# A change to a kernel

A Trainium2 kernel in Tile for eight cores. Each change is traced through the code before it is run; then its result is given, and at the end why.

## The inputs

From the reference program:

~~~python
D_MODEL = 2048
BATCH = 1
SEQ = 256
DEPTH = 1
POOL_WINDOWS = (2, 4, 8, 16)
POOL_GROUPS = 4
POOL_GROUP_DIM = D_MODEL // 16
POOL_WIDTH = POOL_GROUPS * POOL_GROUP_DIM
SB_HEAD_DIM = 128
SB_HEADS = D_MODEL // 256
SB_WIDTH = SB_HEADS * SB_HEAD_DIM
SB_BLOCK = 128
GLA_HEADS = 4
GLA_DK = D_MODEL // 16
GLA_DV = D_MODEL // 16
GLA_KEY_WIDTH = GLA_HEADS * GLA_DK
GLA_WIDTH = GLA_HEADS * GLA_DV
GLA_RANK = 16
GLA_TAU = 16.0
GLA_CHUNK = 64
N_BRANCH = 3
D_FF = ((8 * D_MODEL // 3 + 255) // 256) * 256
RMS_EPS = 1e-6
IN_WIDTHS = (POOL_WIDTH, SB_WIDTH, SB_WIDTH, SB_WIDTH,
             GLA_KEY_WIDTH, GLA_KEY_WIDTH, GLA_WIDTH, GLA_WIDTH, GLA_RANK,
             N_BRANCH * D_MODEL)
IN_COLS = POOL_WIDTH + 3 * SB_WIDTH + 2 * GLA_KEY_WIDTH + 2 * GLA_WIDTH + GLA_RANK + N_BRANCH * D_MODEL
kernel_name = "hybrid_pool_stickbreak_gla_gated"
_first_inputs = setup_float32
_narrow_inputs = setup_float32
~~~

The reference program's inputs, by name, type and shape, before any split over the cores:

~~~text
x: bfloat16 [1, 256, 2048]
c: bfloat16 [1, 2048]
w_ada: bfloat16 [1, 2048, 12288]
b_ada: bfloat16 [1, 12288]
g_norm1: bfloat16 [1, 2048]
w_in: bfloat16 [1, 2048, 11792]
w_pool: bfloat16 [1, 4, 128, 128]
pool_scale: bfloat16 [1, 4, 128]
sb_q_gain: bfloat16 [1, 128]
sb_k_gain: bfloat16 [1, 128]
gla_w_a2: bfloat16 [1, 16, 512]
gla_b_a2: bfloat16 [1, 512]
gla_out_gain: bfloat16 [1, 128]
w_br_pool: bfloat16 [1, 512, 2048]
w_br_sb: bfloat16 [1, 1024, 2048]
w_br_gla: bfloat16 [1, 512, 2048]
w_out: bfloat16 [1, 2048, 2048]
g_norm2: bfloat16 [1, 2048]
w_ff_gate: bfloat16 [1, 2048, 5632]
w_ff_up: bfloat16 [1, 2048, 5632]
w_ff_down: bfloat16 [1, 5632, 2048]
~~~

## The kernel

This version passes the check below. Parts that the changes do not touch are left out, as marked.

~~~python
import numpy as np
import ml_dtypes
from concourse import mybir, bass
import concourse.replica_groups as rg
BF = mybir.dt.bfloat16
F32 = mybir.dt.float32
U8 = mybir.dt.uint8
AF = mybir.ActivationFunctionType
OP = mybir.AluOpType
P = 128
D = 2048
KT = 16
FF = 704
EPS = 1e-6
LEVELS = (64, 32, 16, 8, 4, 2, 1)
RSP = float(P ** -0.5)
def input_shard_spec():
    return {}
def _consts():
    j = np.arange(P)[:, None]
    i = np.arange(P)[None, :]
    lower = (j > i).astype(np.uint8)
# ... lines 23 to 46 left out
def kernel(tc, ins, outs):
# ... lines 48 to 61 left out
    def after(a, b):
        tc.add_manual_dep(a.ins, b.ins.name,
                          mybir.DependencyInfo(mybir.DependencyClass.Sync, mybir.DependencyReason.DATA), reason="order")
    def wload(dst, src, depth=3, gate=None):
        i_ = nc.sync.dma_start(out=dst, in_=src)
        if gate is not None:
            after(i_, gate)
        elif len(last) >= depth:
            after(i_, last[-depth])
        last.append(i_)
        return i_
    def kload(dst, src, parts=2, gate=None):
        v = src.rearrange("(k p) c -> p k c", p=P)
        n = dst.shape[1] // parts
        for h in range(parts):
            wload(dst[:, h * n:(h + 1) * n, :], v[:, h * n:(h + 1) * n, :], gate=gate if h == 0 else None)
    with tc.sbuf_pool(name="w", bufs=1) as wp, tc.sbuf_pool(name="s", bufs=1) as sp, \
            tc.psum_pool(name="ps", bufs=8) as pp:
        def ps(name, shape=None, dt=F32):
            return pp.tile(shape or [P, 512], dt, name=name, tag="p", bufs=8)
        def w8(name, n=256):
            return wp.tile([P, KT, n], BF, name=name, tag="w8", bufs=6)
        dmy = sp.tile([P, 1], F32, name="dmy")
        dmo = sp.tile([P, 1], F32, name="dmo")
        nc.vector.memset(dmy[:], 0.0)
        def preload(f):
            nc.scalar.activation(dmo[:], dmy[:], f)
        preload(AF.Tanh)
        stg = sp.tile([P, P], BF, name="stg")
        nc.vector.memset(stg[:], 0.0)
        cst8 = sp.tile([P, 4 * P], U8, name="cst8")
# ... lines 93 to 97 left out
        ones = sp.tile([P, P], BF, name="ones")
        nc.vector.memset(ones[:], 1.0)
        mhalf = sp.tile([P, 2], F32, name="mhalf")
# ... lines 101 to 111 left out
        wa_own = sp.tile([P, 2, 16], BF, name="wa_own")
# ... lines 113 to 116 left out
        for t in range(2):
            xt_ = sp.tile([P, D], BF, name=f"x{t}", tag=f"e{t}")
            wload(xt_[:], x[t * P:(t + 1) * P, :])
            xt.append(xt_)
        wada = {}
        def load_ada(j, parts=2):
            wada[j] = w8(f"wada{j}")
            kload(wada[j][:], w_ada[:, bass.ds(pid * 256 + j * D, 256)], parts)
# ... lines 125 to 132 left out
        mod = sp.tile([P, 12], F32, name="mod")
        m1f = sp.tile([P, 20], F32, name="m1")
        m1 = m1f[:].bitcast(BF)
        m1rf = sp.tile([P, 8, 20], F32, name="m1r")
        m1r = m1rf[:].bitcast(BF)
        g4 = sp.tile([P, 4, 256], BF, name="g4")
        sg = sp.tile([P, 256], BF, name="sg")
        qk = sp.tile([P, 2, 256], F32, name="qk")
        snd = sp.tile([P, 256], F32, name="snd", tag="k1", bufs=2)
        vn = sp.tile([P, 2, 256], BF, name="vn")
        snv = sp.tile([P, 256], BF, name="snv")
        ys = [sp.tile([P, 256], BF, name=f"ys{i}") for i in range(2)]
        yr = [sp.tile([P, 8, 256], BF, name=f"yr{i}") for i in range(2)]
        ms = [sp.tile([P, 2, P], BF, name=f"ms{t}") for t in range(2)]
        mr = [sp.tile([P, 8, 2, P], BF, name=f"mr{t}") for t in range(2)]
        XW = (129, 130)
        xsf = [sp.tile([P, XW[t]], F32, name=f"xs{t}") for t in range(2)]
        xs = [b[:].bitcast(BF) for b in xsf]
        xrf = [sp.tile([P, 8, XW[t]], F32, name=f"xr{t}") for t in range(2)]
        xr = [b[:].bitcast(BF) for b in xrf]
        os_ = [sp.tile([P, 256], BF, name=f"os{t}") for t in range(2)]
        or_ = [mr[t][:].rearrange("p r c f -> p r (c f)") for t in range(2)]
        fr = [yr[t][:].rearrange("p r f -> p (r f)").rearrange("p (c r f) -> p c r f", c=2, r=8) for t in range(2)]
        wblk = {}
        def load_blk(name, off, width=P):
            if width == 256:
                wblk[name] = w8(name)
                kload(wblk[name][:], w_in[:, bass.ds(off, width)])
            else:
                wblk[name] = wp.tile([P, KT, width], BF, name=f"w_{name}", tag="w4", bufs=6)
                kload(wblk[name][:], w_in[:, bass.ds(off, width)])
        wA = w8("wA", 272)
        wA_src = w_in[:, bass.ds(pid // 4 * 256 + (1 - hb * par) * (hb * 1024 + par * 512 + 3584), 256)].rearrange("(k p) c -> p k c", p=P)
        pmat = sp.tile([P, 384], BF, name="pmat")
        parc = sp.tile([P, 2], F32, name="parc")
        wa2 = sp.tile([16, P], BF, name="wa2")
        ba2 = sp.tile([1, P], BF, name="ba2")
        wpool = sp.tile([P, P], BF, name="wpool")
        nc.sync.dma_start(out=wa2[:], in_=ins["gla_w_a2"][0][:, bass.ds(pg * 128, 128)])
        nc.sync.dma_start(out=ba2[:], in_=ins["gla_b_a2"][:, bass.ds(pg * 128, 128)])
        nc.sync.dma_start(out=parc[:], in_=par_d[bass.ds(pid, 1)].rearrange("g s t -> (g s) t"))
        wload(wA[:, 0:8, 0:256], wA_src[:, 0:8])
        wload(wA[:, 8:10, 0:256], wA_src[:, 8:10])
# ... lines 176 to 180 left out
        wload(wblk["X"][:, 8:16], wX_src[:, 8:16])
        nc.sync.dma_start(out=wpool[:], in_=ins["w_pool"][0][bass.ds(pg, 1)].rearrange("g c d -> (g c) d"))
        nc.sync.dma_start(out=pmat[:], in_=pool_d[bass.ds(pg, 1)].rearrange("g s t -> (g s) t"))
        load_blk("C", pg * 128 + par * (pg * 128 - 2560) + 5120, 256)
        xo = sp.tile([P, 2, 256], BF, name="xo")
        for j in range(2):
            load_blk(f"G{j}", pid * 256 + (5648 + j * D), 256)
        ident = sp.tile([P, P], F32, name="ident")
        identb = sp.tile([P, P], BF, name="identb")
        nc.vector.tensor_copy(out=identb[:], in_=eye8)
        nc.vector.tensor_copy(out=ident[:], in_=eye8)
        col = sp.tile([P, 40], F32, name="col")
        th = sp.tile([P, KT], F32, name="th")
        hc = sp.tile([P, KT], F32, name="hc")
        cT = sp.tile([P, KT], BF, name="cT")
        qgs = sp.tile([P, 1], F32, name="qgs")
        BAD, G1, G2, QG, KG, PSC, OG = 16, 28, 30, 32, 33, 34, 35
        def small():
            pst = ps("pst", [P, P], BF)
            nc.tensor.transpose(pst[:], stg[:], identb[:])
            nc.vector.tensor_copy(out=col[:], in_=pst[:, 0:40])
            nc.scalar.activation(th[:], col[:, 0:16], AF.Tanh, scale=0.5)
            nc.vector.tensor_scalar(out=hc[:], in0=col[:, 0:16], scalar1=0.5, scalar2=None, op0=OP.mult)
            nc.vector.scalar_tensor_tensor(out=cT[:], in0=th[:], scalar=1.0, in1=hc[:], op0=OP.add, op1=OP.mult)
            nc.vector.tensor_scalar(out=qgs[:], in0=col[:, QG:QG + 1], scalar1=RSP, scalar2=None, op0=OP.mult)
        def rsqrt_mean(buf):
            nc.gpsimd.tensor_tensor(out=buf, in0=buf, in1=mhalf[:, 0:buf.shape[-1]], op=OP.pow)
        def ada(j, dst=None):
            pm = [ps(f"pm{c}") for c in range(2)]
            for k in range(KT):
                for c in range(2):
                    mm_ = nc.tensor.matmul(pm[c][:, 0:1], wada[j][:, k, c * P:(c + 1) * P], cT[:, k:k + 1],
                                     start=(k == 0), stop=(k == KT - 1))
            dst = mod[:, 2 * j:2 * j + 2] if dst is None else dst
            for c in range(2):
                i = BAD + 2 * j + c
                w_ = nc.vector.tensor_tensor(out=dst[:, c:c + 1], in0=pm[c][:, 0:1], in1=col[:, i:i + 1], op=OP.add)
            return mm_
        shared = [m1rf[:], g4[:, 1:4], qk[:, 1], vn[:, 1]] + [b[:] for b in yr + mr + xrf]
        with tc.collective(replica_groups=[list(range(8))], shared_outs=shared, sems=18) as cc:
            sems = list(cc.sems)
            def bcast(dst, src, repeat=None, rearrange=None):
                s = sems.pop()
                inc = cc.remote_dma_broadcast_einops(dst, src, remote_sem=s, repeat=repeat, rearrange=rearrange)
                cc.wait_inc(s, inc, acquire=[dst])
            blks = [nc.cur_bb.bb]
            def swap(dst, *sends):
                s = sems.pop()
                for arm in tc.SwitchCoreId([mybir.EngineType.Pool], n=128):
                    for xor, to, src in sends:
                        peer = rg.get_cc_xor_peer_info(arm.logical, xor)
                        cc.remote_dma(to, src, remote_sem=s, pid=peer.peer_pid, routing_id=peer.peer_routing_id, dma_engine_mask=peer.peer_dma_mask)
                blks.append(nc.cur_bb.bb)
                cc.wait_inc(s, 16 * len(sends), acquire=[dst])
            def warm(n):
                pw = ps("pw")
                for _ in range(n):
                    nc.tensor.matmul(pw[:, 0:256], identb[:], identb[:].unsqueeze(1).to_broadcast([P, 2, P]), start=True, stop=True)
            ss = sp.tile([P, 2, 2], F32, name="ss")
            xns = [sp.tile([P, D], BF, name=f"xn{t}", tag=f"e{2 + t}") for t in range(2)]
            rs1 = sp.tile([P, 2], F32, name="rs1")
            xnT = sp.tile([P, KT, 256], BF, name="xnT")
            for t in range(2):
# ... lines 244 to 246 left out
                r_ = rs1[:, t:t + 1]
                nc.gpsimd.tensor_tensor(out=r_, in0=ss[:, t, 0:1], in1=ss[:, t, 1:2], op=OP.add)
                nc.gpsimd.tensor_scalar(out=r_, in0=r_, scalar1=1.0 / D, scalar2=EPS, op0=OP.mult, op1=OP.add)
                rsqrt_mean(r_)
            for t in range(2):
                nc.vector.tensor_scalar(out=xns[t][:], in0=xt[t][:], scalar1=rs1[:, t:t + 1], scalar2=None, op0=OP.mult)
            warm(12)
            small()
            cst = sp.tile([P, 17 * P], BF, name="cst")
            bits = sp.tile([P, 17 * P], U8, name="bits")
            def unpack(a, b):
                for n in range(a, b):
                    nc.vector.tensor_scalar(out=bits[:, n * P:(n + 1) * P], in0=cst8[:, n // 8 * P:(n // 8 + 1) * P],
                                            scalar1=n % 8, scalar2=1, op0=OP.logical_shift_right, op1=OP.bitwise_and)
            for t in range(2):
                nc.gpsimd.tensor_copy(out=xo[:, t, :], in_=xt[t][:, bass.ds(gpid * 256, 256)])
            for t in range(2):
                for q in range(2):
# ... lines 265 to 269 left out
                    if q == 0:
                        nc.scalar.copy(out=dst, in_=pt[:])
                    else:
                        nc.vector.tensor_copy(out=dst, in_=pt[:])
            ada(1)
            warm(8)
            nc.vector.scalar_tensor_tensor(out=m1f[:, 0:2], in0=mod[:, 2:4], scalar=1.0, in1=col[:, G1:G1 + 2], op0=OP.add, op1=OP.mult)
            m1b = nc.vector.tensor_copy(out=m1[:, 8:40], in_=wa_own[:].rearrange("p c a -> p (c a)"))
            a0w = ada(0, m1f[:, 2:4])
            after(last[gA], a0w)
            bcast(m1rf[:], m1f[:], repeat="R p f -> S p R f")
            warm(10)
            nc.gpsimd.tensor_copy(out=wA[:, :, 256:272].rearrange("p (r c) a -> p r c a", c=2), in_=m1r[:, :, 8:40].rearrange("p r (c a) -> p r c a", c=2))
            hT = sp.tile([P, KT, 256], BF, name="hT")
            who = "DADDADDADDADDADP"
            for k in range(KT):
                r, c = divmod(k, 2)
                sc, sh = m1rf[:, r, c:c + 1], m1rf[:, r, 2 + c:3 + c]
                if who[k] == "A":
                    nc.scalar.activation(hT[:, k, :], xnT[:, k, :], AF.Identity, scale=sc, bias=sh)
                else:
                    e_ = nc.vector if who[k] == "D" else nc.gpsimd
                    e_.tensor_scalar(out=hT[:, k, :], in0=xnT[:, k, :], scalar1=sc, scalar2=sh, op0=OP.mult, op1=OP.add)
            unpack(0, 17)
            nc.gpsimd.tensor_copy(out=cst[:, 0:9 * P], in_=bits[:, 0:9 * P])
            preload(AF.Softplus)
            late = sp.tile([P, 2048], F32, name="late", tag="xnT")
            x1n = late[:, 768:1280].rearrange("p (t c) -> p t c", t=2)
            v2 = sp.tile([P, 2], F32, name="v2")
            gah = sp.tile([P, 2], F32, name="gah")
            AW = (P, P + 1)
            sx2 = [sp.tile([P, 2, P], BF, name=f"sx2{t}") for t in range(2)]
            fs = [sp.tile([P, 2, 8, P], BF, name=f"fs{t}", tag=f"e{1 + 2 * t}") for t in range(2)]
            def projT(name, c, p_):
                for k in range(KT):
                    nc.tensor.matmul(p_[:, 0:256], wblk[name][:, k, c * P:(c + 1) * P], hT[:, k, :], start=(k == 0), stop=(k == KT - 1))
                    yield
# ... lines 307 to 321 left out
            def fill(n):
                for _ in range(n):
                    if next(queue, 1) == 1:
                        return
            def bc(ap, n):
                return ap.unsqueeze(1).to_broadcast([P, n, P])
            pA = [ps(f"pA{t}") for t in range(2)]
            for k in range(KT):
                for t in range(2):
                    nc.tensor.matmul(pA[t][:, 0:272], hT[:, k, t * P:(t + 1) * P], wA[:, k, :], start=(k == 0), stop=(k == KT - 1))
            lo = sp.tile([P, 2, 16], BF, name="lo")
            for t in range(2):
                nc.vector.tensor_copy(out=lo[:, t, :], in_=pA[t][:, 256:272])
            for t in range(2):
                nc.scalar.copy(out=g4[:, 0, t * P:(t + 1) * P], in_=pA[t][:, bass.ds(shb * P, P)])
            for t in range(2):
                nc.vector.tensor_copy(out=sg[:, t * P:(t + 1) * P], in_=pA[t][:, bass.ds((1 - vhb) * P, P)])
# ... lines 339 to 341 left out
            lowT = sp.tile([16, 256], BF, name="lowT")
# ... lines 343 to 353 left out
            gn = sp.tile([P, 256], BF, name="gn")
# ... lines 355 to 357 left out
            for t in range(2):
                w_ = nc.vector.tensor_copy(out=snd[:, t * P:(t + 1) * P], in_=pX1[t][:, bass.ds((1 - vpar) * P, P)])
            for t in range(2):
                nc.scalar.copy(out=qk[:, 0, t * P:(t + 1) * P], in_=pX1[t][:, bass.ds(spar * P, P)])
            ssq = sp.tile([P, 4], F32, name="ssq")
            rqk = sp.tile([P, 4], F32, name="rqk")
            sqj = sp.tile([P, P], BF, name="sqj")
            def sumsq(b):
                for t in range(2):
                    nc.scalar.activation(sqj[:], qk[:, b, t * P:(t + 1) * P], AF.Square, accum_out=ssq[:, 2 * b + t:2 * b + t + 1])
                r_ = ssq[:, 2 * b:2 * b + 2]
                nc.gpsimd.tensor_scalar(out=r_, in0=r_, scalar1=1.0 / P, scalar2=EPS, op0=OP.mult, op1=OP.add)
                rsqrt_mean(r_)
            swap(qk[:, 1], (1, qk[:, 1], snd[:]))
            sumsq(0)
            sbm = sp.tile([P, 384], BF, name="sbm")
# ... lines 374 to 376 left out
            sbn = sp.tile([P, 384], F32, name="sbn")
            nc.gpsimd.tensor_scalar(out=sbn[:], in0=sbm[:], scalar1=-1.0, scalar2=30000.0, op0=OP.add, op1=OP.mult)
            E = sp.tile([P, 2, 8, P], BF, name="E", tag="e0")
            qe = sp.tile([P, 2, 8, P], BF, name="qe", tag="e1")
            ke = sp.tile([P, 2, 8, P], BF, name="ke", tag="e2")
            gt_ = sp.tile([P, D], BF, name="gt", tag="e3")
# ... lines 383 to 396 left out
            qkg = sp.tile([P, 512], BF, name="qkg")
# ... lines 398 to 403 left out
            for b in range(2):
                src_ = ssq[:, bass.ds(2 * gpar, 2)] if b == 0 else ssq[:, bass.ds(2 - 2 * gpar, 2)]
                nc.gpsimd.tensor_copy(out=rqk[:, 2 * b:2 * b + 2], in_=src_)
            fill(25)
            qks = sp.tile([P, 2, 2, P], F32, name="qks")
            for b in range(2):
                slot = bass.ds(vpar if b == 0 else 1 - vpar, 1)
                for t in range(2):
                    nc.vector.tensor_scalar(out=qks[:, b, t, :], in0=qk[:, slot, t * P:(t + 1) * P].rearrange("p o f -> p (o f)"),
                                            scalar1=rqk[:, 2 * b + t:2 * b + t + 1], scalar2=None, op0=OP.mult)
            fill(8)
            pqT = ps("pqT")
            for t in range(2):
                nc.tensor.transpose(pqT[:, t * P:(t + 1) * P], qks[:, 0, t, :], ident[:])
            qn = sp.tile([P, 256], F32, name="qn", tag="k2", bufs=2)
            kn = sp.tile([P, 256], F32, name="kn", tag="k2", bufs=2)
            nc.vector.tensor_scalar(out=qn[:], in0=pqT[:, 0:256], scalar1=qgs[:], scalar2=None, op0=OP.mult)
            pkT = ps("pkT")
            for t in range(2):
                nc.tensor.transpose(pkT[:, t * P:(t + 1) * P], qks[:, 1, t, :], ident[:])
            nc.vector.tensor_scalar(out=kn[:], in0=pkT[:, 0:256], scalar1=col[:, KG:KG + 1], scalar2=None, op0=OP.mult)
            w_ = nc.scalar.copy(out=snv[:].rearrange("p (t f) -> p t f", t=2), in_=pC[:, :, 0:P])
            nc.vector.tensor_copy(out=vn[:, 0].rearrange("p (t f) -> p t f", t=2), in_=pC[:, :, P:256])
            swap(vn[:, 1], (1, vn[:, 1], snv[:]))
# ... lines 428 to 443 left out
            wl = wp.tile([P, KT, 896], BF, name="wl")
# ... lines 445 to 448 left out
            kload(wu[:], ins["w_ff_up"][0][:, bass.ds(pid * FF + 448, 256)])
            wd = []
            for i in range(6):
                t_ = wp.tile([P, D], BF, name=f"wd{i}", tag="w4", bufs=6)
                wd.append(t_)
                n, o = (64, 0) if i == 0 else (P, i * P - 64)
                if i == 0:
                    nc.gpsimd.memset(t_[64:P, :], 0.0)
                wload(t_[0:n, :], ins["w_ff_down"][0][bass.ds(pid * FF + o, n), :])
            load_ada(5)
            thr = sp.tile([P, 256], F32, name="thr", tag="k3")
            nc.scalar.activation(thr[:].rearrange("p (t f) -> p t f", t=2), pC[:, :, 0:P], AF.Tanh, scale=0.5)
            preload(AF.Softplus)
            sr = sp.tile([P, 256], F32, name="sr")
            nc.vector.scalar_tensor_tensor(out=sr[:].rearrange("p (t f) -> p t f", t=2), in0=thr[:].rearrange("p (t f) -> p t f", t=2), scalar=1.0,
                                           in1=pC[:, :, 0:P], op0=OP.add, op1=OP.mult)
            nc.vector.tensor_tensor(out=qe[:, 1], in0=bc(q1, 8), in1=E[:, 1], op=OP.mult)
            nc.vector.tensor_tensor(out=ke[:, 1, 0:7], in0=bc(k1, 7), in1=E[:, 1, 0:7], op=OP.mult)
            fill(8)
            sm = sp.tile([P, 2, 8, P], BF, name="sm", tag="e0")
            def scores(t):
                o = 1 if t == 0 else 0
                for h in range(2):
                    pS = ps("pS")
                    for i in range(4):
                        l = 4 * h + i
                        dst = pS[:, i * P:(i + 1) * P]
                        if l < 7:
                            nc.tensor.matmul(dst, ke[:, t, o + l, :], qe[:, t, o + l, :], start=True, stop=True)
                        else:
                            nc.tensor.matmul(dst, kg[:, t * P:(t + 1) * P], qg[:, t * P:(t + 1) * P], start=True, stop=True)
                    nc.vector.tensor_tensor(out=sm[:, t, 4 * h:4 * h + 4, :].rearrange("p l i -> p (l i)"), in0=pS[:],
# ... lines 481 to 484 left out
            spz = sp.tile([P, 384], F32, name="spz", tag="m15", bufs=2)
            lb = sp.tile([P, 384], F32, name="lb", tag="m15", bufs=2)
            lkm = sp.tile([P, 384], BF, name="lkm")
# ... lines 488 to 490 left out
            nc.vector.tensor_tensor(out=lb[:], in0=pZ[:, 0:384], in1=spz[:], op=OP.subtract)
            nc.vector.tensor_tensor(out=lb[:], in0=lb[:], in1=sbn[:], op=OP.add)
            fill(17)
            pA2 = ps("pA2")
# ... lines 495 to 497 left out
            aw = sp.tile([P, 384], BF, name="aw")
            nc.scalar.activation(aw[:], lb[:], AF.Exp)
            scores(0)
            def uv(t):
                return g4[:, bass.ds(2 - 2 * thb, 1), t * P:(t + 1) * P].rearrange("p o f -> p (o f)")
            pP = ps("pP")
            nc.tensor.matmul(pP[:, 0:256], uv(0), pmat[:, 0:256], start=True, stop=False)
            nc.tensor.matmul(pP[:, P:256], uv(1), pmat[:, 256:384], start=False, stop=True)
            plT = sp.tile([P, 256], BF, name="plT")
            nc.scalar.copy(out=plT[:], in_=pP[:, 0:256])
            sc2 = sp.tile([P, 2], F32, name="sc2")
            nc.gpsimd.tensor_tensor(out=sc2[:, 0:1], in0=col[:, PSC:PSC + 1], in1=parc[:, 0:1], op=OP.mult)
# ... lines 510 to 513 left out
            sx = sp.tile([P, P], BF, name="sx")
            nc.scalar.copy(out=sx[:], in_=pS[:, 0:P])
            fill(9)
            pY = ps("pY")
            def vnt(t):
                return vn[:, bass.ds(1 - tpar, 1), t * P:(t + 1) * P].rearrange("p o f -> p (o f)")
            nc.tensor.matmul(pY[:, 0:P], vnt(0), aw[:, 0:P], start=True, stop=True)
            nc.tensor.matmul(pY[:, P:256], vnt(0), aw[:, P:256], start=True, stop=False)
            nc.tensor.matmul(pY[:, P:256], vnt(1), aw[:, 256:384], start=False, stop=True)
            nc.scalar.copy(out=ys[0][:], in_=pY[:, 0:256])
            bcast(yr[0][:], ys[0][:], repeat="R p f -> S p R f")
            pP2 = ps("pP2")
            nc.tensor.matmul(pP2[:, 0:256], wpool[:], plT[:], start=True, stop=True)
            yp = sp.tile([P, 256], F32, name="yp", tag="k3")
            nc.vector.tensor_scalar(out=yp[:], in0=pP2[:, 0:256], scalar1=sc2[:, 0:1], scalar2=None, op0=OP.mult)
            fill(8)
            pO = ps("pO")
            for t in range(2):
                dst = pO[:, t * P:(t + 1) * P]
                for l in range(8):
                    nc.tensor.matmul(dst, sm[:, t, l, :], uv(t), start=(l == 0), stop=(l == 7 and t == 0))
                if t == 1:
                    nc.tensor.matmul(dst, sx[:], uv(0), start=False, stop=True)
            sso = sp.tile([P, 2], F32, name="sso")
            for t in range(2):
                nc.scalar.activation(sqj[:], pO[:, t * P:(t + 1) * P], AF.Square, scale=RSP, accum_out=sso[:, t:t + 1])
            nc.gpsimd.tensor_scalar(out=sso[:], in0=sso[:], scalar1=1.0 / P, scalar2=EPS, op0=OP.mult, op1=OP.add)
            rsqrt_mean(sso[:])
            yn = sp.tile([P, 256], BF, name="yn")
            for t in range(2):
                ts_ = slice(t * P, (t + 1) * P)
                nc.vector.scalar_tensor_tensor(out=yn[:, ts_], in0=pO[:, ts_], scalar=sso[:, t:t + 1], in1=sr[:, ts_], op0=OP.mult, op1=OP.mult)
            fill(20)
            pyT = ps("pyT", [P, 256], BF)
            for t in range(2):
                nc.tensor.transpose(pyT[:, t * P:(t + 1) * P], yn[:, t * P:(t + 1) * P], identb[:])
            w_ = nc.vector.scalar_tensor_tensor(out=ys[1][:], in0=pyT[:], scalar=sc2[:, 1:2], in1=yp[:], op0=OP.mult, op1=OP.add)
            after(last[gates[0]], w_)
            bcast(yr[1][:], ys[1][:], repeat="R p f -> S p R f")
            fill(1000)
            pto = ps("pto", [P, 2, 256], BF)
            for c in range(2):
                for t in range(2):
                    nc.tensor.transpose(pto[:, c, t * P:(t + 1) * P], xo[:, t, c * P:(c + 1) * P], identb[:])
            xx = sp.tile([P, 4, 256], F32, name="xx", tag="e0")
            xoT, x1T = xx[:, 0:2], xx[:, 2:4]
            nc.vector.tensor_copy(out=xoT, in_=pto[:])
            def br(t):
                tok = slice(t * P, (t + 1) * P)
                for c in range(2):
                    pb = ps("pb")
                    cs = slice(c * P, (c + 1) * P)
                    srcs = ((1, [(r, r, 0) for r in range(8)]), (0, [(12 + g, 2 * g + 1, 1) for g in range(4)]),
                            (2, [(8 + g, 2 * g, 1) for g in range(4)]))
                    for b, lst in srcs:
                        for n, (wk, r, j) in enumerate(lst):
                            nc.tensor.matmul(pb[:, b * P:(b + 1) * P], wbr[:, wk, cs], yr[j][:, r, tok], start=(n == 0), stop=(n == len(lst) - 1))
                    mg = sp.tile([P, 3, P], BF, name="mg", tag="m15", bufs=2)
                    nc.vector.scalar_tensor_tensor(out=mg[:], in0=gt[:, c, :, tok], scalar=1.0, in1=pb[:, 0:384].rearrange("p (b t) -> p b t", b=3),
                                                   op0=OP.add, op1=OP.mult)
                    nc.vector.tensor_tensor(out=mg[:, 0], in0=mg[:, 0], in1=mg[:, 1], op=OP.add)
                    w_ = nc.vector.tensor_tensor(out=ms[t][:, c, :], in0=mg[:, 0], in1=mg[:, 2], op=OP.add)
                if t:
                    after(last[gates[1]], w_)
                bcast(mr[t][:], ms[t][:], repeat="R p c f -> S p R c f")
            act = [sp.tile([P, 6, P], BF, name="act0", tag="e2"),
                   late[:, 0:384].bitcast(BF).rearrange("p (m t) -> p m t", m=6)]
            for t in range(2):
                nc.gpsimd.memset(act[t][64:P, 0, :], 0.0)
            def wo(t, c):
                tok = slice(t * P, (t + 1) * P)
                aw_ = AW[t]
                po = ps("po")
                for k in range(KT):
                    r, cc_ = divmod(k, 2)
                    nc.tensor.matmul(po[:, 0:P], wout[:, k, c * P:(c + 1) * P], mr[t][:, r, cc_, :], start=(k == 0), stop=(k == KT - 1))
                nc.vector.scalar_tensor_tensor(out=x1T[:, c, tok], in0=po[:, 0:P], scalar=gah[:, c:c + 1], in1=xoT[:, c, tok], op0=OP.mult, op1=OP.add)
                nc.scalar.activation(sx2[t][:, c], x1T[:, c, tok], AF.Square)
                nc.vector.tensor_scalar(out=xs[t][:, c * aw_:c * aw_ + P], in0=x1T[:, c, tok], scalar1=v2[:, c:c + 1], scalar2=None, op0=OP.mult)
            def wo_send(t):
                aw_ = AW[t]
                pq = ps("pq")
                for c in range(2):
                    nc.tensor.matmul(pq[:, 0:1], sx2[t][:, c, :], ones[:, 0:1], start=(c == 0), stop=(c == 1))
                w_ = nc.vector.tensor_copy(out=xsf[t][:, aw_:aw_ + 1], in_=pq[:, 0:1])
                after(last[gates[2 + t]], w_)
                bcast(xrf[t][:], xsf[t][:], repeat="R p f -> S p R f")
            br(0)
            br(1)
            ada(4)
            nc.vector.scalar_tensor_tensor(out=v2[:], in0=mod[:, 8:10], scalar=1.0, in1=col[:, G2:G2 + 2], op0=OP.add, op1=OP.mult)
            ada(2)
            nc.vector.tensor_scalar(out=gah[:], in0=mod[:, 4:6], scalar1=0.5, scalar2=None, op0=OP.mult)
            warm(1)
            wo(0, 0)
            wo(0, 1)
            wo(1, 0)
            wo_send(0)
            wo(1, 1)
            ada(3)
            for c in range(2):
                nc.vector.tensor_copy(out=xs[1][:, c * AW[1] + P:c * AW[1] + P + 1], in_=mod[:, 6 + c:7 + c])
            px1 = [ps(f"px1{t}") for t in range(2)]
            for t in range(2):
                for c in range(2):
                    nc.tensor.transpose(px1[t][:, c * P:(c + 1) * P], x1T[:, c, t * P:(t + 1) * P], ident[:])
            wo_send(1)
            def col_src(src):
                cb = sp.tile([P, P], F32, name="cb", bufs=2)
                nc.vector.tensor_copy(out=cb[:], in_=src.to_broadcast([P, P]))
                return cb
            def col_out(dst, cb):
                pc = ps("pc")
                nc.tensor.matmul(pc[:, 0:P], cb[:], ident[:], start=True, stop=True)
                nc.vector.tensor_copy(out=dst, in_=pc[:, 0:P])
            def col_bcast(dst, src):
                col_out(dst, col_src(src))
            shc = sp.tile([P, 2, 6], F32, name="shc")
            rsb = [late[:, 1536 + t * P:1664 + t * P] for t in range(2)]
            def rs2(t):
                s8 = sp.tile([P, 1], F32, name="s8", bufs=2)
                nc.vector.reduce_sum(out=s8[:], in_=xrf[t][:, :, AW[t]:AW[t] + 1].rearrange("p r o -> p (r o)"), axis=mybir.AxisListType.X)
                nc.gpsimd.tensor_scalar(out=s8[:], in0=s8[:], scalar1=1.0 / D, scalar2=EPS, op0=OP.mult, op1=OP.add)
                rsqrt_mean(s8[:])
                return s8
            def ffmm(t, lhs):
                p_ = ps("pf")
                for k in range(KT):
                    r, c = divmod(k, 2)
                    nc.tensor.matmul(p_[:, 0:AW[t]], lhs(k), xr[t][:, r, c * AW[t]:(c + 1) * AW[t]], start=(k == 0), stop=(k == KT - 1))
                return p_
            SLt = sp.tile([P, 2048], F32, name="SLt", tag="hT")
            SL = [SLt[:, t * 768:(t + 1) * 768].rearrange("p (m t) -> p m t", m=6) for t in range(2)]
            def gate_mm(t, j):
                if j < 2:
                    return ffmm(t, lambda k: wg[:, k, j * P:j * P + P])
                return ffmm(t, lambda k: wl[:, k, (j - 2) * P:(j - 1) * P])
            def gate_post(t, j, p_):
                n = 64 if j == 5 else P
                if t == 1 and j > 1:
                    nc.vector.tensor_copy(out=shc[:, 0, j:j + 1], in_=p_[:, P:P + 1])
                tg = sp.tile([P, P], F32, name="tg", bufs=3)
                nc.vector.tensor_tensor(out=tg[0:n], in0=p_[0:n, 0:P], in1=rsb[t][0:n, :], op=OP.mult)
                nc.scalar.activation(SL[t][64:P, j, :], tg[0:64], AF.Silu, bias=shc[0:64, 0, j:j + 1])
                if n == P:
                    nc.scalar.activation(SL[t][0:64, j + 1, :], tg[64:P], AF.Silu, bias=shc[64:P, 0, j:j + 1])
            def up_mm(t, m):
                if m < 4:
                    return ffmm(t, lambda k: wl[:, k, 384 + m * P:512 + m * P])
                return ffmm(t, lambda k: wu[:, k, (m - 4) * P:(m - 3) * P])
            def up_post(t, m, p_):
                a0 = 64 if m == 0 else 0
                if t == 1 and m:
                    nc.vector.tensor_copy(out=shc[:, 1, m:m + 1], in_=p_[:, P:P + 1])
                sh = shc[a0:P, 1, m:m + 1] if m else shc[a0:P, 0, 5:6]
                tu = sp.tile([P, P], F32, name="tu", bufs=5)
                nc.vector.tensor_tensor(out=tu[a0:P], in0=p_[a0:P, 0:P], in1=rsb[t][a0:P, :], op=OP.mult)
                nc.vector.scalar_tensor_tensor(out=act[t][0:P - a0, m, :], in0=tu[a0:P], scalar=sh, in1=SL[t][a0:P, m, :], op0=OP.add, op1=OP.mult)
            def down(t, c, mid=None, parts=1):
                n = P // parts
                for h in range(parts):
                    tok = slice(h * n, (h + 1) * n)
                    for q in range(2):
                        split = 2 if q == 1 and h == 1 else 1
                        pds = [ps("pd") for _ in range(split)]
                        for i in range(4):
                            s = 4 * q + i
                            pd = pds[i * split // 4]
                            for m in range(6):
                                nc.tensor.matmul(pd[:, i * n:(i + 1) * n], wd[m][:, s * 256 + c * P:s * 256 + c * P + P], act[t][:, m, tok],
                                                 start=(m == 0), stop=(m == 5))
                        if h == 0 and q == 0 and mid:
                            mid()
                        for e in range(split):
                            g = 4 // split
                            dst = fs[t][:, c, 4 * q + e * g:4 * q + e * g + g, tok]
                            src = pds[e][:, e * g * n:(e + 1) * g * n].rearrange("p (s t) -> p s t", s=g)
                            if q:
                                w_ = nc.scalar.copy(out=dst, in_=src)
                            else:
                                nc.vector.tensor_copy(out=dst, in_=src)
                    bcast(fr[t][:, c, :, tok], fs[t][:, c, :, tok], rearrange="R p S c -> S p R c")
                return w_
            dga = sp.tile([P, 2, P], BF, name="dga")
            fsum = sp.tile([P, 2, P], BF, name="fsum")
            def fin1():
                pf = ps("pfin")
                for c in range(2):
                    nc.tensor.matmul(pf[:, c * P:(c + 1) * P], fsum[:, c, :], dga[:, c, :], start=True, stop=True)
                nc.vector.tensor_tensor(out=os_[1][:], in0=pf[:, 0:256], in1=x1n[:, 1, :], op=OP.add)
                bcast(or_[1], os_[1][:], repeat="R p f -> S p R f")
            def fin0():
                pf = [ps("pfin") for _ in range(3)]
                def send(h):
                    q = slice(h * 64, h * 64 + 64)
                    nc.vector.tensor_tensor(out=os_[0][q, P:256], in0=pf[1 + h][q, 0:P], in1=x1n[q, 0, P:256], op=OP.add)
                    bcast(or_[0][q], os_[0][q], repeat="R p f -> S p R f")
                for r in range(8):
                    nc.tensor.matmul(pf[0][:, 0:P], fr[0][:, 0, r, :], dga[:, 0, :], start=(r == 0), stop=(r == 7))
                nc.vector.tensor_tensor(out=os_[0][:, 0:P], in0=pf[0][:, 0:P], in1=x1n[:, 0, 0:P], op=OP.add)
                warm(5)
                for r in range(8):
                    nc.tensor.matmul(pf[1][0:64, 0:P], fr[0][:, 1, r, 0:64], dga[:, 1, :], start=(r == 0), stop=(r == 7))
                send(0)
                warm(3)
                for r in range(8):
                    nc.tensor.matmul(pf[2][:, 0:P], fr[0][:, 1, r, :], dga[:, 1, :], start=(r == 0), stop=(r == 7))
                send(1)
            def store(t):
                st = []
                for h in range(2 - t):
                    q = slice(h * 64, h * 64 + 64) if t == 0 else slice(0, P)
                    st.append(nc.sync.dma_start(out=out[t * P + q.start:t * P + q.stop, :], in_=or_[t][q].rearrange("p r c -> p (r c)")))
                return st
            p0 = [ps("pf") for _ in range(2)]
            for q in range(4):
                for j in range(2):
                    for k in range(4 * q, 4 * q + 4):
                        r, c = divmod(k, 2)
                        nc.tensor.matmul(p0[j][:, 0:AW[0]], wg[:, k, j * P:(j + 1) * P], xr[0][:, r, c * AW[0]:(c + 1) * AW[0]],
                                         start=(k == 0), stop=(k == KT - 1))
            col_bcast(rsb[0], rs2(0)[:])
            s81 = rs2(1)
            p1 = [gate_mm(1, j) for j in range(2)]
            cb1 = col_src(s81[:])
            for j in range(2):
                nc.vector.tensor_copy(out=shc[:, 0, j:j + 1], in_=p1[j][:, P:P + 1])
            for j in range(2):
                gate_post(0, j, p0[j])
            col_out(rsb[1], cb1)
            for j in range(2):
                gate_post(1, j, p1[j])
            pg_ = {(t, j): ps("pf") for j in (2, 3, 4) for t in range(2)}
            for q in range(4):
                for j in (2, 3, 4):
                    for t in range(2):
                        for k in range(4 * q, 4 * q + 4):
                            r, c = divmod(k, 2)
                            nc.tensor.matmul(pg_[t, j][:, 0:AW[t]], wl[:, k, (j - 2) * P:(j - 1) * P], xr[t][:, r, c * AW[t]:(c + 1) * AW[t]],
                                             start=(k == 0), stop=(k == KT - 1))
            for j in (2, 3, 4):
                for t in (1, 0):
                    gate_post(t, j, pg_[t, j])
            for t in range(2):
                nc.vector.tensor_copy(out=x1n[:, t, :], in_=px1[t][:, 0:256])
            pu = {(t, j): ps("pf") for j in (5, 6) for t in range(2)}
            for q in range(4):
                for j in (5, 6):
                    for t in range(2):
                        for k in range(4 * q, 4 * q + 4):
                            r, c = divmod(k, 2)
                            nc.tensor.matmul(pu[t, j][:, 0:AW[t]], wl[:, k, (j - 2) * P:(j - 1) * P], xr[t][:, r, c * AW[t]:(c + 1) * AW[t]],
                                             start=(k == 0), stop=(k == KT - 1))
            for t in (1, 0):
                gate_post(t, 5, pu[t, 5])
                up_post(t, 0, pu[t, 5])
            for t in (1, 0):
                up_post(t, 1, pu[t, 6])
            for m in range(2, 6):
                for t in (1, 0):
                    up_post(t, m, up_mm(t, m))
            down(1, 0)
            ada(5)
            for c in range(2):
                nc.vector.tensor_scalar(out=dga[:, c, :], in0=identb[:], scalar1=mod[:, 10 + c:11 + c], scalar2=None, op0=OP.mult)
            down(1, 1)
            def presum(c):
                with nc.allow_low_precision("sum of eight bf16 partials, rounded once"):
                    nc.vector.reduce_sum(out=fsum[:, c, :], in_=fr[1][:, c].rearrange("p r t -> p t r"), axis=mybir.AxisListType.X)
            presum(0)
            down(0, 0)
            presum(1)
            lastw = down(0, 1, fin1, 2)
            store(1)
            fin0()
            store(0)
        kinds = {"InstTensorLoad", "InstMemset", "InstMatmult", "InstActivation", "InstTensorTensor", "InstTensorScalarPtr", "InstTensorCopy", "InstTensorReduce",
                 "InstRemoteDMABroadcastHostgenTriggerAnt"}
        for bb in blks:
            prev = {}
            for i_ in list(bb.instructions):
                if type(i_).__name__ not in kinds:
                    continue
                e_ = i_.engine
                if e_ in prev:
                    tc.add_manual_dep(i_, prev[e_], mybir.DependencyInfo(mybir.DependencyClass.NoSync, mybir.DependencyReason.DATA), reason="order")
                prev[e_] = i_.name
~~~

## The check

Each version is built for the chip and then run in the instruction-level simulator with its race detector on. The run must end, and the outputs must be finite and agree with the reference within bounds. A version can fail by a data race, a semaphore race, a deadlock, NaN or inf, wrong values, a read of memory that it has not written, or a refusal by the build. The simulator fills memory that was never written with NaN and refuses most reads of bytes that still belong to an earlier tile. Tile gives a tile its slot at its first write; tiles of one tag take their slots in the order in which the code first writes them, while other ready work may be reordered; a deadlock over slots is found when the kernel is built.

## Change 1, to the kernel above

~~~diff
--- before.py
+++ after.py
@@ -580,13 +580,15 @@
                    late[:, 0:384].bitcast(BF).rearrange("p (m t) -> p m t", m=6)]
             for t in range(2):
                 nc.gpsimd.memset(act[t][64:P, 0, :], 0.0)
-            def wo(t, c):
-                tok = slice(t * P, (t + 1) * P)
-                aw_ = AW[t]
+            def wo_mm(t, c):
                 po = ps("po")
                 for k in range(KT):
                     r, cc_ = divmod(k, 2)
                     nc.tensor.matmul(po[:, 0:P], wout[:, k, c * P:(c + 1) * P], mr[t][:, r, cc_, :], start=(k == 0), stop=(k == KT - 1))
+                return po
+            def wo_post(t, c, po):
+                tok = slice(t * P, (t + 1) * P)
+                aw_ = AW[t]
                 nc.vector.scalar_tensor_tensor(out=x1T[:, c, tok], in0=po[:, 0:P], scalar=gah[:, c:c + 1], in1=xoT[:, c, tok], op0=OP.mult, op1=OP.add)
                 nc.scalar.activation(sx2[t][:, c], x1T[:, c, tok], AF.Square)
                 nc.vector.tensor_scalar(out=xs[t][:, c * aw_:c * aw_ + P], in0=x1T[:, c, tok], scalar1=v2[:, c:c + 1], scalar2=None, op0=OP.mult)
@@ -605,19 +607,18 @@
             ada(2)
             nc.vector.tensor_scalar(out=gah[:], in0=mod[:, 4:6], scalar1=0.5, scalar2=None, op0=OP.mult)
             warm(1)
-            wo(0, 0)
-            wo(0, 1)
-            wo(1, 0)
+            for c in range(2):
+                wo_post(0, c, wo_mm(0, c))
+            po_ = wo_mm(1, 0)
             wo_send(0)
-            wo(1, 1)
-            ada(3)
-            for c in range(2):
-                nc.vector.tensor_copy(out=xs[1][:, c * AW[1] + P:c * AW[1] + P + 1], in_=mod[:, 6 + c:7 + c])
+            wo_post(1, 0, po_)
+            wo_post(1, 1, wo_mm(1, 1))
+            ada(3, xs[1][:, 0:2 * AW[1]].rearrange("p (c w) -> p c w", c=2)[:, :, P])
             px1 = [ps(f"px1{t}") for t in range(2)]
+            wo_send(1)
             for t in range(2):
                 for c in range(2):
                     nc.tensor.transpose(px1[t][:, c * P:(c + 1) * P], x1T[:, c, t * P:(t + 1) * P], ident[:])
-            wo_send(1)
             def col_src(src):
                 cb = sp.tile([P, P], F32, name="cb", bufs=2)
                 nc.vector.tensor_copy(out=cb[:], in_=src.to_broadcast([P, P]))
@@ -706,8 +707,9 @@
                 pf = [ps("pfin") for _ in range(3)]
                 def send(h):
                     q = slice(h * 64, h * 64 + 64)
-                    nc.vector.tensor_tensor(out=os_[0][q, P:256], in0=pf[1 + h][q, 0:P], in1=x1n[q, 0, P:256], op=OP.add)
+                    w_ = nc.vector.tensor_tensor(out=os_[0][q, P:256], in0=pf[1 + h][q, 0:P], in1=x1n[q, 0, P:256], op=OP.add)
                     bcast(or_[0][q], os_[0][q], repeat="R p f -> S p R f")
+                    return w_
                 for r in range(8):
                     nc.tensor.matmul(pf[0][:, 0:P], fr[0][:, 0, r, :], dga[:, 0, :], start=(r == 0), stop=(r == 7))
                 nc.vector.tensor_tensor(out=os_[0][:, 0:P], in0=pf[0][:, 0:P], in1=x1n[:, 0, 0:P], op=OP.add)
@@ -715,16 +717,15 @@
                 for r in range(8):
                     nc.tensor.matmul(pf[1][0:64, 0:P], fr[0][:, 1, r, 0:64], dga[:, 1, :], start=(r == 0), stop=(r == 7))
                 send(0)
-                warm(3)
                 for r in range(8):
                     nc.tensor.matmul(pf[2][:, 0:P], fr[0][:, 1, r, :], dga[:, 1, :], start=(r == 0), stop=(r == 7))
-                send(1)
-            def store(t):
-                st = []
-                for h in range(2 - t):
-                    q = slice(h * 64, h * 64 + 64) if t == 0 else slice(0, P)
-                    st.append(nc.sync.dma_start(out=out[t * P + q.start:t * P + q.stop, :], in_=or_[t][q].rearrange("p r c -> p (r c)")))
-                return st
+                return send(1)
+            def store(t, gate):
+                for h in range(2):
+                    q = slice(h * 64, h * 64 + 64)
+                    i_ = nc.sync.dma_start(out=out[t * P + q.start:t * P + q.stop, :], in_=or_[t][q].rearrange("p r c -> p (r c)"))
+                    if h == t:
+                        after(i_, gate)
             p0 = [ps("pf") for _ in range(2)]
             for q in range(4):
                 for j in range(2):
@@ -770,23 +771,35 @@
             for t in (1, 0):
                 up_post(t, 1, pu[t, 6])
             for m in range(2, 6):
-                for t in (1, 0):
-                    up_post(t, m, up_mm(t, m))
-            down(1, 0)
+                up_post(1, m, up_mm(1, m))
+            pd1 = [[ps("pd") for q in range(2)] for c in range(2)]
+            def down1(m):
+                for c in range(2):
+                    for q in range(2):
+                        for i in range(4):
+                            s = 4 * q + i
+                            nc.tensor.matmul(pd1[c][q][:, i * P:(i + 1) * P], wd[m][:, s * 256 + c * P:s * 256 + c * P + P], act[1][:, m, :],
+                                             start=(m == 0 and i == 0), stop=(m == 5 and i == 3))
+                        if m == 5:
+                            copy = nc.scalar.copy if q else nc.vector.tensor_copy
+                            copy(out=fs[1][:, c, 4 * q:4 * q + 4, :], in_=pd1[c][q][:].rearrange("p (s t) -> p s t", s=4))
+                    if m == 5:
+                        bcast(fr[1][:, c], fs[1][:, c], rearrange="R p S c -> S p R c")
+            for m in range(4):
+                up_post(0, 2 + m, up_mm(0, 2 + m))
+                for d in ((0, 1), (2, 3), (4, 5), ())[m]:
+                    down1(d)
             ada(5)
             for c in range(2):
                 nc.vector.tensor_scalar(out=dga[:, c, :], in0=identb[:], scalar1=mod[:, 10 + c:11 + c], scalar2=None, op0=OP.mult)
-            down(1, 1)
             def presum(c):
                 with nc.allow_low_precision("sum of eight bf16 partials, rounded once"):
                     nc.vector.reduce_sum(out=fsum[:, c, :], in_=fr[1][:, c].rearrange("p r t -> p t r"), axis=mybir.AxisListType.X)
-            presum(0)
-            down(0, 0)
-            presum(1)
-            lastw = down(0, 1, fin1, 2)
-            store(1)
-            fin0()
-            store(0)
+            down(0, 0, lambda: [presum(c) for c in range(2)])
+            fin1()
+            lastw = down(0, 1, None, 2)
+            store(1, lastw)
+            store(0, fin0())
         kinds = {"InstTensorLoad", "InstMemset", "InstMatmult", "InstActivation", "InstTensorTensor", "InstTensorScalarPtr", "InstTensorCopy", "InstTensorReduce",
                  "InstRemoteDMABroadcastHostgenTriggerAnt"}
         for bb in blks:
~~~

### Trace

1. Hunks in order.
- `wo` splits into `wo_mm` (PSUM `po`, reads `wout`, `mr`) and `wo_post` (writes `x1T`, `sx2`, `xs`).
- Call order changes: `wo_send(0)` comes after `wo_mm(1, 0)` but before `wo_post(1, 0, po_)`; `ada(3)` writes into `xs[1]` directly; `wo_send(1)` moves ahead of the `px1` transposes.
- `send` and `fin0` return the vector add; `warm(3)` goes.
- `store` takes a gate and always writes two 64-row halves.
- Up and down phases: t=1 goes first, then t=0 interleaved with `down1`, using four PSUM tiles `pd1` with new start and stop flags.
- The tail: `presum` becomes a `mid` of `down(0, 0)`; `fin1` runs before `down(0, 1, None, 2)`; the stores carry gates.

2. `wo_mm`/`wo_post`. Does each operand still exist at use? `wo_post` needs `po`, `gah`, `xoT`, `v2`; `gah` and `v2` are written just above the calls. `po_` holds one bank across `wo_send(0)`, which takes one for `pq`. `wo_send(0)` reads `sx2[0]` and `xs[0]`, filled by `wo_post(0, 0)` and `wo_post(0, 1)`. Closed.

3. `ada(3, xs[1][:, 0:2 * AW[1]].rearrange(...)[:, :, P])`. With AW[1]=129, the slice is 258 bf16 and the view picks 128 and 257. The old copies wrote `c*129+128`, the same places. `dst[:, c:c+1]` is [128,1] on SBUF, bf16, at even bytes, with in0 from PSUM and in1 `col`: one PSUM input, legal. The rounding to bf16 is the same single one.
Is `xs[1]` complete before its send? Columns 0-127, 128, 129-256, 257, then `xsf[1]` column 129 (bf16 258-259): all 260 are covered. `mod[:, 6:8]` is now unwritten; the printed readers use 2:4, 4:6, 8:10 and 10:12. No printed reader remains.

4. Gated loads. Can `after(last[gates[2 + t]], w_)` now form a cycle? It makes an already issued load wait for the copy in `wo_send(t)`. For t=0 the predecessors of that copy shrink by `wo_post(1, 0)`. For t=1 they are `wo_post(1, *)`, with `ada(3)` ahead in program order as before. Nothing gated is newly needed earlier. How `gates` is filled is left out, but the predecessors only fall. `px1` is first written after `pq` of `wo_send(1)`; its readers are unmoved.

5. `pd1` flags. For tile (c,q), m=0: i=0 has start=True, columns 0-127; i=1..3 have start=False on columns 128-511. Does the missing start add stale data? The Trainium skill's PSUM page says a `first_mm` matmul clears the bits of the whole 2 KiB bank on the quadrants it writes, and M=128 covers all four. So i=1..3 find clear bits and overwrite. For m=1..5 (a middle trip m=3, i=2) bits are set and it adds. Start=True occurs only once per bank, so no partial sum is lost. With start on each i at m=0 only, the sums would also survive only by order; here the idiom is the disjoint-column one the page names.
Could i=1 run before i=0? All four share `wd[0]` and `act[1][:, 0, :]`, so readiness is equal, and the closing loop over `blks` ties `InstMatmult` to its predecessor on the engine. PE matmuls complete in program order by the skill's TensorE page. Closed.

6. Stop only at m=5, i=3. Columns 0-383 see no stop. The PSUM page says `last_mm` has no observable effect. The passing `pP` also reads columns 0-127 whose only matmul has stop=False, after a later matmul into the same bank with stop=True, so the builder and simulator take such a read. The copies read the whole bank after all 24 matmuls, by the tile dependency.

7. Coverage: `((0, 1), (2, 3), (4, 5), ())` gives each m once, m=5 last. `act[1][:, m]` is written by `up_post(1, m)`, m=0,1 earlier and 2..5 in the loop above; rows 64-127 of m=0 come from the memset. `shc[:, 1, m]` is written in the t=1 post, before the t=0 post reads it. `fs[1][:, c, 4q:4q+4, :]` is [128,4,128], matching the rearranged bank.

8. PSUM slots. `pd1` takes four at the first `down1(0)`. `up_mm(0, 3..5)` needs one at a time, released by `up_post`; `px1` was released by the `x1n` copies before `pu`. `down1(5)` evacuates all four before `ada(5)` needs two and `down(0, 0)` needs two. No first write waits on something behind it on PE. No slot cycle.

9. Semaphores. `sems=18`. Tail before: down(1,·) 2, down(0,0) 1, down(0,1) in two parts 2, fin1 1, fin0 2 = 8. After: `down1` 2, then 1, 1, 2, 2 = 8. The total is unchanged. Each pop is a fresh semaphore and every core runs the same order, so no wait shares increments.

10. Remote overwrites. `fr[1]` lies in `yr[1]`: a core sends it after `act[1]`, which needs `xr[1]` from all cores; each peer's `xs[1]` needs every `ms[1]`, which follows the peer's last `yr` reads in `br(1)`; matmuls complete in order. `or_[1]` lies in `mr[1]`: `fin1` needs `fr[1]` from all peers, and each peer sent it after its `wo_mm(1, *)`. Moving `fin1` earlier keeps this chain. `or_[0]`, in `mr[0]`, still follows `fr[0]` of all.

11. `presum` as `mid`: parts=1, so h=0, q=0 calls it once, computing c=0 and 1. Vector waits there for `fr[1]` ahead of the q=0 copy. Could cores hold each other? Every `fr[1]` broadcast comes from `down1`, earlier on every core, so it does not depend on that copy. `dga` precedes it; `fin1` reads `fsum` and `x1n[:, 1]`, both written. `allow_low_precision` is still around the reduction. mid=None is skipped.

12. Stores. store(1): rows 128-191, 192-255, the second gated on `lastw`, the final scalar copy of `down(0, 1)`. store(0): rows 0-63 gated on the `send(1)` add, 64-127 free. All 256 rows are written once. Both gates precede the stores in program order and need no store. Data order comes from `acquire=[dst]`, not from the gate. Without `warm(3)` only a dummy bank goes; no wait goes with it.

13. Weighing: no fault found. The riskiest new access is the start=False writes to columns 128-511 of `pd1`, closed by `start=(m == 0 and i == 0)` clearing the bank first. The left-out gate and load lines leave a small doubt. The forecast is that this version passes.

Verdict before the run: it passes the check (chance of passing: 86 in 100).

### Result

The version passed the check.

## Why change 1 passed

A near version read memory that it had not written, or went out of bounds:

~~~text
concourse.bass_interp.WorkerFailure: Worker process crashed during simulation: 1 (exit code 1), 2 (exit code 1), 3 (exit code 1), 4 (exit code 1), 5 (exit code 1), 6 (exit code 1), 7 (exit code 1), 8 (exit code 1)
Worker 1 raised RuntimeError: Attempt to read data for sbuf tensor xs1_163 (id: 35) accessed memory that's partially uninitialized
(The other workers' errors are in this exception's `raised`, and on stderr.)
~~~

From that version to this one:

~~~diff
--- before.py
+++ after.py
@@ -614,5 +614,5 @@
             wo_post(1, 0, po_)
             wo_post(1, 1, wo_mm(1, 1))
-            ada(3, xs[1].rearrange("p (c w) -> p c w", c=2)[:, :, P])
+            ada(3, xs[1][:, 0:2 * AW[1]].rearrange("p (c w) -> p c w", c=2)[:, :, P])
             px1 = [ps(f"px1{t}") for t in range(2)]
             wo_send(1)
@@ -780,5 +780,5 @@
                             s = 4 * q + i
                             nc.tensor.matmul(pd1[c][q][:, i * P:(i + 1) * P], wd[m][:, s * 256 + c * P:s * 256 + c * P + P], act[1][:, m, :],
-                                             start=(m == 0 and i == 0), stop=(m == 5))
+                                             start=(m == 0 and i == 0), stop=(m == 5 and i == 3))
                         if m == 5:
                             copy = nc.scalar.copy if q else nc.vector.tensor_copy
~~~

The easiest place to break is the view that `ada(3, ...)` now writes. `xs[1]` is `xsf[1]` seen as bf16: `XW[1]` is 130, so it is 260 elements wide, but the payload is two blocks of `AW[1]` = 129, followed by one fp32 at `xsf[1][:, 129:130]`, which is bf16 258-259.

The passing line cuts `0:2 * AW[1]` first, so w = 129 and `[:, :, P]` picks 128 and 257. `wo_post` fills 0-127 and 129-256, and `wo_send(1)` fills 258-259. All 260 are written before `bcast(xrf[1][:], xsf[1][:], ...)`.

The near version split all 260, giving w = 130 and columns 128 and 258. Column 257 then had no writer, and 258 was later covered by the fp32 copy. The message, "sbuf tensor xs1_163 ... partially uninitialized", names that tensor; the reader is likely the broadcast of `xsf[1]`. The rule comes from the message: here the read must find every byte written. The widths come from the code.

The new bank flags in `down1` also hold. The PSUM page says a `first_mm` matmul clears the whole bank's bits, so only `i == 0` at `m == 0` may start.

On a chip. No chip run of this version is shown, and a pass in the simulator leaves that open.

The trace in hindsight. Step 3 decided it: it computed 128 and 257 and covered all 260 elements, exactly what the near version lacked. Step 13 ranked `pd1` as riskiest; the near run failed at `xs[1]`.

Step 5 is false in "With start on each i at m=0 only, the sums would also survive only by order": by the PSUM page, the starts at i=1, 2 and 3 clear earlier bits, so m=1 overwrites columns 0-383 and the m=0 terms of i=0, 1 and 2 are lost (not run).

The result settles the doubt in step 4 about the left-out `gates`, for the simulator: no deadlock arose.

To carry over. When a write is redirected through a rearranged view of a packed buffer, compute the block width from the slice actually split, and check that the picked columns plus the other writers cover every element sent.
